# A change to a kernel

A Trainium2 kernel in raw Bass. Each change is traced through the code before it is run; then its result is given, and at the end why.

## The inputs

From the reference program:

~~~python
D_MODEL = 1024
BATCH = 1
SEQ = 256
DEPTH = 2
N_MIXERS = 2
N_MLA_LAYERS = (DEPTH + 1) // 2
N_SB_LAYERS = DEPTH // 2
BLOCK_Q = 128
EPS = 1e-6
MLA_HEADS = 8
MLA_Q_LORA = 384
MLA_KV_LORA = 256
MLA_NOPE = 128
MLA_ROPE = 64
MLA_V = 128
ROPE_THETA = 10000.0
POS_OFFSET_MAX = 4096
SB_HEADS = 8
SB_HEAD_DIM = D_MODEL // SB_HEADS
MEM_LEN = 256
MEM_HEADS = 4
MEM_HEAD_DIM = 128
D_FF = 4 * D_MODEL
NEG_BIG = -1e30
N_A_LAYERS = DEPTH // 2
N_B_LAYERS = DEPTH - N_A_LAYERS
ALPHA = (2.0 * DEPTH) ** 0.25
BETA = (8.0 * DEPTH) ** -0.25
LN_EPS = 1e-5
NEG_INF = -1e30
RET_HEADS = 4
RET_QK_DIM = D_MODEL // RET_HEADS
RET_V_DIM = 2 * D_MODEL // RET_HEADS
RET_CHUNK = 128
RET_IN = 2 * RET_HEADS * RET_QK_DIM + 2 * RET_HEADS * RET_V_DIM
NSA_HEADS = 16
NSA_GROUPS = 4
NSA_REP = NSA_HEADS // NSA_GROUPS
NSA_HEAD_DIM = D_MODEL // NSA_HEADS
N_BRANCH = 3
CMP_STRIDE = 16
CMP_LEN = 2 * CMP_STRIDE
CMP_HIDDEN = 256
SLC_BLOCK = 64
SLC_TOPK = 16
WINDOW = 512
Q_BLOCK = 128
def setup_inputs(seed=0):
    out = dict(first_inputs(seed))
    for name, value in second_inputs(seed + 1).items():
        if name != "x":
            out[name + "_2"] = value
    return out
def setup_inputs(seed=0):
    import zlib
    import numpy as np
    out = dict(_drawn_inputs(seed))
    spreads = {}
    factors = {'norm_mix': 3.725,
     'norm_cross': 8.0,
     'norm_mem': 7.554,
     'mla_g_q': 8.0,
     'mla_g_kv': 5.909,
     'ada_b_2': 3.32,
     'kv_ada_b_2': 29.213,
     'cmp_pe_2': 8.0,
     'cmp_b1_2': 62.566}
    for name, (base, spread) in spreads.items():
        noise = np.random.default_rng([zlib.crc32(name.encode()), seed]).standard_normal(out[name].shape)
        drawn = base * np.exp(spread * noise) if base else spread * noise
        out[name] = jnp.asarray(drawn.astype(out[name].dtype))
    for name, factor in factors.items():
        out[name] = (out[name] * factor).astype(out[name].dtype)
    return out
~~~

## The kernel

This version passes the check below. Parts that the changes do not touch are left out, as marked.

~~~python
import concourse.bass as bass
import numpy as np
from concourse import mybir
from contextlib import ExitStack
F32 = mybir.dt.float32
F32R = mybir.dt.float32r
I32 = mybir.dt.int32
U32 = mybir.dt.uint32
ALU = mybir.AluOpType
ACT = mybir.ActivationFunctionType
AX_X = mybir.AxisListType.X
P = 128
D = 1024
C = D // P
T = 256
TB = T // P
# ... lines 17 to 20 left out
MLA_H, Q_LORA, KV_LORA, NOPE, ROPE = 8, 384, 256, 128, 64
QC, KVC = Q_LORA // P, KV_LORA // P
SB_H, XA_H, HD = 8, 4, 128
RET_H, RET_DK, RET_DV = 4, 256, 512
NSA_H, NSA_G, NSA_D = 16, 4, 64
CMP_STRIDE, CMP_LEN, CMP_HID = 16, 32, 256
N_CMP = T // CMP_STRIDE - 1
# ... lines 28 to 32 left out
MASKED = -1e30
# ... lines 34 to 37 left out
    (1, 80, "c_2"), (2, 0, "ada_b_2"),
]
# ... lines 40 to 50 stand in the diff
UNITS = first_units()
MODS = DEPTH * 48 + 16
# ... lines 53 to 62 left out
def shape_constants():
    f = np.float32
    part = np.arange(P)
    eye = np.eye(P, dtype=f)
# ... lines 67 to 74 stand in the diff
    cmp_one = cmp_open.astype(f).reshape(P, -1)
    inv_freq = (f(ROPE_THETA) ** (-np.arange(0, ROPE, 2, dtype=f) / f(ROPE))).astype(f)
    inv_col = inv_freq[(part % ROPE) % (ROPE // 2)][:, None]
# ... lines 78 to 80 left out
    half = np.zeros((ROPE, ROPE), f)
# ... lines 82 to 84 left out
    rot = np.zeros((P, P), f)
    rot[:ROPE, :ROPE] = rot[ROPE:, ROPE:] = half
    twice = np.zeros((P, P), f)
    twice[:ROPE] = np.concatenate([np.eye(ROPE, dtype=f)] * 2, axis=1)
    rot_twice = np.zeros((P, P), f)
    rot_twice[:ROPE] = np.concatenate([half] * 2, axis=1)
    first = np.concatenate([strict, rot, twice, rot_twice], axis=1)
# ... lines 92 to 99 left out
        decay.append(np.concatenate([near, far, near], axis=1) * RET_DK ** -0.5)
# ... lines 101 to 106 left out
    def up(self, k=1):
        self.n += k
        return self.n
def build(nc, I, out):
    with ExitStack() as ctx:
        def sb(name, shape, dt=F32):
            return ctx.enter_context(nc.sbuf_tensor(name, shape, dt))
        def sem(name):
            return ctx.enter_context(nc.semaphore(name))
# ... lines 116 to 120 left out
        tile_ring = sb("tile_ring", [P, RING, D])
        w_high = sb("w_high", [P, 2, D], F32R)
        w_low = sb("w_low", [P, 2, D], F32R)
# ... lines 124 to 129 stand in the diff
        mods = sb("mods", [P, MODS + 3 * C])
        shifts = mods[:, MODS:]
        cmp_w2 = sb("cmp_w2", [P, 2, 2, NSA_D])
# ... lines 133 to 139 left out
        small = sb("small", [P, 64])
        arena = sb("arena", [P, P * T])
        ps = ctx.enter_context(nc.psum_tensor("ps", [P, 8, 512], F32))
        at = 0
        def const(n):
            nonlocal at
# ... lines 146 to 152 stand in the diff
        V_MIX, V_CROSS, V_MEM, V_MLP, V_FINAL = 0, 16, 32, 48, 64
# ... lines 154 to 158 left out
        def region(start):
            pos = [start]
            def take(*dims):
                n = int(np.prod(dims))
                ap = arena[:, pos[0]:pos[0] + n]
                pos[0] += n
                assert pos[0] <= P * T
                if len(dims) == 2:
                    ap = ap.rearrange("p (a b) -> p a b", b=dims[1])
                if len(dims) == 3:
                    ap = ap.rearrange("p (a b c) -> p a b c", b=dims[1], c=dims[2])
                return ap
            take.pos = pos
            return take
        mem = region(0)
        prob = mem(3, TB * T)
        fail = mem(2, TB * T)
        cum = mem(TB * T)
        probT = mem(2, 2 * T)
        QK = mem(2 * C, T)
        QT, KT = QK[:, 0:C, :], QK[:, C:2 * C, :]
        VT = mem(TB, D)
        oT = mem(16, T)
        sq = mem(16, T)
# ... lines 183 to 190 stand in the diff
        lat = mem(6, T)
# ... lines 192 to 202 left out
        mem = region(shared_end)
# ... lines 204 to 209 left out
        mem = region(shared_end)
        raw = mem(2, NSA_G, T)
        blk = mem(2, CMP_LEN // 2, NSA_G * N_CMP)
        b1_row = mem(2, CMP_HID)[0:1, :, :]
        hid_rows = mem(2, CMP_HID)[0:NSA_G * N_CMP, :, :]
# ... lines 215 to 220 stand in the diff
        gates = arena[:, :].rearrange("p (i t) -> p i t", t=T)
        mem = region(P * T // 2)
# ... lines 223 to 242 left out
        unit_done = sem("unit_done")
        unit_taken = sem("unit_taken")
        operand_ready = sem("operand_ready")
        dve_step = sem("dve_step")
        act_step = sem("act_step")
# ... lines 248 to 263 left out
        scores_taken = sem("scores_taken")
        exp_asked = sem("exp_asked")
        exp_done = sem("exp_done")
        tail_ready = sem("tail_ready")
        probs_ready = sem("probs_ready")
        probs_turned = sem("probs_turned")
        turned_taken = sem("turned_taken")
        out_done = sem("out_done")
        out_taken = sem("out_taken")
        hidden_ready = sem("hidden_ready")
# ... lines 274 to 279 stand in the diff
        keys_loaded = sem("keys_loaded")
# ... lines 281 to 294 left out
        def turned(b):
            return ps[:, (6, 3)[b % 2], :]
        def bank(u):
            return ps[:, u % BANKS, :]
        def bank2(u, n=T):
            return ps[:, u % BANKS, 0:2 * n].rearrange("p (a t) -> p a t", t=n)
        block = ctx.enter_context(nc.Block())
        @block.sync
        def _(sp):
# ... lines 304 to 306 left out
            freed = [None] * RING
# ... lines 308 to 482 left out
            def issue_q(i, s):
                src = w_in[:, :, 512 * (i // 2):512 * (i // 2) + 512].rearrange("p c (e n) -> p c e n", e=2)
                dst = ring[:, s, :].rearrange("p (c r e d) -> p c r e d", r=2, e=2, d=NSA_D)
                for r in range(2):
                    for e in range(2):
                        col = P * (i % 2) + NSA_D * r
                        sp.dma_start(dst[:, :, r, e, :], src[:, :, e, col:col + NSA_D]).then_inc(loaded[s], 16)
            panels(4, issue_q, by_unit())
            units.up(4)
            def issue_gate(i, s):
                sp.dma_start(ring[:, s, 0:C * 48].rearrange("p (c n) -> p c n", n=48),
                             w_in[:, :, D:D + 48]).then_inc(loaded[s], 16)
            panels(1, issue_gate, by_unit())
            units.up(1)
            w_o = I["nsa_w_o_2"][0].rearrange("(p2 e r d) n -> p2 e d r n", e=2, r=4, d=NSA_D)
            def issue_wo(i, s):
                for e in range(2):
                    sp.dma_start(ring[e * NSA_D:(e + 1) * NSA_D, s, :].rearrange("p (c n) -> p c n", n=D),
# ... lines 501 to 506 left out
            sp.wait_ge(unit_taken, units.n)
# ... lines 508 to 510 left out
        def _(pool):
# ... lines 512 to 525 left out
            for l in range(DEPTH):
# ... lines 527 to 534 left out
                wide = iota.unsqueeze(1).broadcast_to([P, 8, P])
                with pool.Fori(0, T // 16) as j:
                    for b in range(2):
                        pool.wait_ge(unit_done, j * 4 + (u0 + 2 * b - 2))
                        cols = slots[:, 1, bass.ds(j * 16 + b * 8, 8)].unsqueeze(2).broadcast_to([P, 8, P])
                        nc.gpsimd.tensor_tensor(hot_col[:, b, :, :], wide, cols, ALU.subtract).then_inc(col_diff, 1)
        @block.tensor
        def _(pe):
# ... lines 543 to 552 left out
            def open_unit():
                u = units.n
                units.up()
                if u >= BANKS:
                    pe.wait_ge(unit_taken, u - BANKS + 1)
                return u
            def all_taken():
                pe.wait_ge(unit_taken, units.n)
# ... lines 561 to 664 left out
            def open_sums(src):
# ... lines 666 to 676 stand in the diff
                    if i + 1 < n:
                        begin(i + 1)
                    if 1 <= i <= n:
                        b = items.n + i - 1
                        pe.wait_ge(probs_ready, b + 1)
                        turn(i - 1, prob[:, b % 3, :], turned(b)).then_inc(probs_turned, 1)
                    if i >= 2:
                        k, b = i - 2, items.n + i - 2
                        pe.wait_ge(turned_taken, b + 1)
                        o = outs.n + k // group
                        if k % group == 0 and o >= 1:
                            pe.wait_ge(out_taken, o)
                        mm = weigh(k, probT[:, b % 2, :], ps[:, 7, :])
                        if k % group == group - 1:
                            mm.then_inc(out_done, 1)
                items.up(n)
# ... lines 693 to 701 stand in the diff
                        mm = nc.tensor.transpose(dst[:, kb * T + b * P:kb * T + (b + 1) * P],
                                                 p[:, b * T + kb * P:b * T + (kb + 1) * P], ident)
                return mm
# ... lines 705 to 711 stand in the diff
            pe.wait_ge(rows_loaded, 16 * (len(VECTOR_ROWS) + 5))
            u = open_unit()
            for a in range(3):
                nc.tensor.transpose(bank(u)[:, a * P:(a + 1) * P], vec_rows[:, a, :], ident)
            nc.tensor.transpose(bank(u)[:, 384:384 + 2 * CMP_LEN], pe_rows[:, :],
                                ident[0:2 * CMP_LEN, 0:2 * CMP_LEN]).then_inc(unit_done, 1)
# ... lines 718 to 776 left out
            nc.tensor.matmul(bank(u)[:, T:2 * T], rot_twice[0:ROPE, :], kpe[0:ROPE, :], start=True, stop=True).then_inc(unit_done, 1)
            for i in range(4):
                u = open_unit()
                nc.tensor.matmul(bank(u)[:, 0:T], rot, qpe[:, i, :], start=True, stop=True).then_inc(unit_done, 1)
            wait_operand()
# ... lines 782 to 793 stand in the diff
            def cross_and_mlp(l):
# ... lines 795 to 800 left out
                def scores(h, dst):
# ... lines 802 to 805 left out
                def weigh(h, pT, dst):
# ... lines 807 to 823 left out
            wait_operand()
# ... lines 825 to 835 stand in the diff
            norms = Count()
# ... lines 837 to 849 left out
            def peer(l):
# ... lines 851 to 872 left out
                def turn(k, j):
# ... lines 874 to 1004 left out
            for i in range(4):
# ... lines 1006 to 1011 left out
                                              start=c == 0, stop=c == C - 1)
# ... lines 1013 to 1051 stand in the diff
            layer_norm()
            wait_operand()
# ... lines 1054 to 1060 left out
        def _(act):
            stats, items, steps, relus = Count(), Count(), Count(), Count()
            split, pairs, row_highs, opens = Count(), Count(), Count(), Count()
            A = nc.scalar.activation
            def deviation(widths, eps):
                act.wait_ge(stats_done, stats.up())
# ... lines 1067 to 1100 stand in the diff
                    act.wait_ge(unit_done, j * BANKS + (u0 + q + 1))
                    if begun or q >= 2:
                        act.wait_ge(hidden_ready, j * BANKS + (r0 + q - 1))
                    A(relu[:, q % 2, :], ps[:, (u0 + q) % BANKS, :], ACT.Relu).then_inc(unit_taken, 1)
# ... lines 1105 to 1135 left out
            def high_rows(src, count, rows0):
                n0, r0 = split.n, row_highs.n
# ... lines 1138 to 1158 left out
            A(c_wide, c_wide, ACT.Silu).then_inc(c_ready, 1)
            act.wait_ge(trig_asked, 1)
            A(cosT, trig[:, 0, :], ACT.Sin)
            A(sinT, trig[:, 1, :], ACT.Sin).then_inc(trig_ready, 1)
# ... lines 1163 to 1169 stand in the diff
            deviation([D], eps_rms)
            act.wait_ge(unit_done, UNITS["sb"] + 4)
            high_columns(8, UNITS["sb"] + 4)
            for i in range(SB_H + 1):
# ... lines 1174 to 1186 stand in the diff
            deviation([D], eps_rms)
            norms = Count()
            def layer_norm(m=None, high=False):
                n = norms.up() - 1
                for b in range(C // 2):
                    act.wait_ge(centered, n * C // 2 + b + 1)
                    pair = slice(2 * b, 2 * b + 2)
                    A(sq[:, pair, :], hT[:, pair, :], ACT.Square).then_inc(squared, 1)
# ... lines 1195 to 1253 left out
            act.wait_ge(unit_done, UNITS["retention"] + 8)
            high_columns(16, UNITS["retention"] + 8)
            act.wait_ge(unit_taken, UNITS["groups"])
            A(gT, gT, ACT.Silu).then_inc(silu_ready, 1)
# ... lines 1258 to 1262 left out
            layer_norm(M_KV)
            for c in range(2):
                act.wait_ge(panel_used, ROWS["compression"] + 2 * (c + 1))
# ... lines 1266 to 1272 stand in the diff
            layer_norm()
        @block.vector
        def _(v):
            units, steps, means, items, outs = (Count() for _ in range(5))
# ... lines 1277 to 1280 left out
            def settle(k=1):
                v.wait_ge(dve_step, steps.up(k))
            def take(count, op, n=1):
                if count >= 2 * BANKS and count % BANKS == 0:
                    u0 = units.n
                    with v.Fori(0, count // BANKS) as j:
                        for k in range(BANKS):
                            v.wait_ge(unit_done, j * BANKS + (u0 + k + 1))
                            op(j * BANKS + k, u0 + k).then_inc(unit_taken, 1)
                    units.up(count)
                else:
                    for i in range(count):
                        v.wait_ge(unit_done, units.up())
                        op(i, units.n - 1).then_inc(unit_taken, 1)
            def copy_pair(dst):
                return lambda i, u: V.tensor_copy(dst[:, bass.ds(i * 2, 2), :], bank2(u))
# ... lines 1297 to 1356 left out
            def rms_apply(dst, src, col, chunks=C):
                v.wait_ge(std_ready, stds.up())
                V.reciprocal(rstd[:, 0:T], std[:, 0:T]).then_inc(dve_step, 1)
# ... lines 1360 to 1364 left out
            def residual(panels):
                v.wait_ge(panel_used, bare.up(panels))
                for b in range(4):
                    pair = hT[:, 2 * b:2 * b + 2, :]
# ... lines 1369 to 1408 stand in the diff
            def attend(n, group, pre, post, out, lift=None):
                for i in range(n + 3):
                    if i >= 3 and (i - 3) % group == group - 1:
                        lift_out(out(i - 3))
                    if i < n:
                        pre(i)
                    if 1 <= i <= n:
                        post(i - 1)
# ... lines 1417 to 1425 stand in the diff
            V.tensor_copy(vecs[:, :], ps[:, 0, 0:384]).then_inc(unit_taken, 1)
            take(4, copy_pair(hT))
# ... lines 1428 to 1432 left out
            V.tensor_scalar(pos_f, pos_f, inv_col, None, ALU.mult).then_inc(dve_step, 1)
            settle()
            turns, wide = pe_tmp[:, 0:T], float(1.5 * 2 ** 23)
            V.tensor_scalar(turns, pos_f, float(1.0 / (2 * np.pi)), None, ALU.mult).then_inc(dve_step, 1)
            settle()
            V.tensor_scalar(turns, turns, wide, None, ALU.add).then_inc(dve_step, 1)
# ... lines 1439 to 1460 left out
            V.tensor_copy(lat[:, 4, :], ps[:, (units.n - 1) % BANKS, 0:T]).then_inc(unit_taken, 1)
            v.wait_ge(unit_taken, units.n)
            operand(V.tensor_tensor(sq[:, 0:5, :], lat[:, 0:5, :], lat[:, 0:5, :], ALU.mult))
            v.wait_ge(std_ready, stds.up())
            V.reciprocal(rstd[:, :], std[:, :]).then_inc(dve_step, 1)
            settle()
            for c in range(QC + KVC):
                a = c >= QC
                ins = V.scalar_tensor_tensor(lat[:, c, :], lat[:, c, :], vecs[:, V_GQ + c:V_GQ + c + 1],
                                             rstd[:, a * T:(a + 1) * T], ALU.mult, ALU.mult)
# ... lines 1471 to 1478 stand in the diff
                    h = 4 * i + 2 * pair
                    take(1, lambda _, u: V.tensor_copy(KT[:, h:h + 2, :], bank2(u)))
# ... lines 1481 to 1483 left out
            for i in range(5):
                v.wait_ge(unit_done, units.up())
                z = bank(units.n - 1)
                if i == 0:
                    V.tensor_tensor(kpe, z[:, 0:T], cosT, ALU.mult).then_inc(dve_step, 1)
                    V.tensor_tensor(pe_tmp[:, 0:T], z[:, T:2 * T], sinT, ALU.mult).then_inc(unit_taken, 1)
                    dst = kpe
                else:
                    dst = qpe[:, i - 1, :]
                    V.tensor_tensor(dst, dst, cosT, ALU.mult).then_inc(dve_step, 1)
                    V.tensor_tensor(pe_tmp[:, 0:T], z[:, 0:T], sinT, ALU.mult).then_inc(unit_taken, 1)
                settle()
                v.wait_ge(unit_taken, units.n)
                ins = V.tensor_tensor(dst, dst, pe_tmp[:, 0:T], ALU.add)
                if i < 4:
# ... lines 1499 to 1505 stand in the diff
                m0 = made.n
                each = a * RING
                def beside(k, j):
                    for i in range(a):
# ... lines 1510 to 1512 left out
                        V.scalar_tensor_tensor(z, z, 1.0, c_wide, ALU.mult, ALU.mult,
                                               accum_out=mods[:, bass.ds(m, 1)]).then_inc(mod_used, 1)
                return beside
            def modulations():
                v.wait_ge(mod_used, MODS)
                V.tensor_tensor(mods[:, 0:M_KV], mods[:, 0:M_KV], vecs[:, V_ADAB:V_ADAB + M_KV], ALU.add).then_inc(dve_step, 1)
# ... lines 1519 to 1533 left out
            def cross_and_mlp(l):
                square(hT[:, :, :])
# ... lines 1536 to 1543 stand in the diff
                settle()
# ... lines 1545 to 1565 left out
            take(4, copy_tokens(VT))
            operand(rms_apply(mn, memT, V_MEM + 8))
# ... lines 1568 to 1591 stand in the diff
            cross_and_mlp(1)
# ... lines 1593 to 1600 left out
            def layer_norm(g, n, panels, high=False):
                V.tensor_scalar(hT[:, :, :], hT[:, :, :], ALPHA, None, ALU.mult).then_inc(dve_step, 1)
# ... lines 1603 to 1614 left out
                for b in range(C // 2):
                    pair = hT[:, 2 * b:2 * b + 2, :]
# ... lines 1617 to 1768 left out
            for h in range(RET_H):
                own = oT[:, 4 * h:4 * h + 4, :]
# ... lines 1771 to 1794 left out
            for c in range(2):
                for g in range(NSA_G):
                    for odd in range(2):
                        half = slice(odd * NSA_D, (odd + 1) * NSA_D)
                        mine = g // 2 * 2 + (g % 2 ^ odd)
                        for part in range(2):
                            at = part * CMP_STRIDE
                            src = raw[half, c, mine, at:at + N_CMP * CMP_STRIDE].rearrange("p (n l e) -> p e l n", e=2, l=CMP_STRIDE // 2)
                            pe_term = peT[half, c, at:at + CMP_STRIDE].rearrange("p (l e) -> p e l", e=2)[:, odd, :]
                            ins = V.tensor_tensor(
                                blk[half, c, at // 2:at // 2 + CMP_STRIDE // 2, g * N_CMP:(g + 1) * N_CMP], src[:, odd, :, :],
                                pe_term.unsqueeze(2).broadcast_to([NSA_D, CMP_STRIDE // 2, N_CMP]), ALU.add)
            operand(ins)
# ... lines 1808 to 1832 stand in the diff
            operand(layer_norm(48 + 40, 3, P))
            for b in range(TB):
# ... lines 1835 to 1840 left out
def kernel(**inputs):
# ... lines 1842 to 1845 left out
    turned = [inputs["ada_w_2"][0].T, inputs["ada_w_2"][1].T, inputs["kv_ada_w_2"].T]
# ... lines 1847 to 1854 left out
~~~

## The check

Each version is built for the chip and then run in the instruction-level simulator with its race detector on. The run must end, and the outputs must be finite and agree with the reference within bounds. A version can fail by a data race, a semaphore race, a deadlock, NaN or inf, wrong values, a read of memory that it has not written, or a refusal by the build. The simulator fills memory that was never written with NaN and refuses most reads of bytes that still belong to an earlier tile.

## Change 1, to the kernel above

~~~diff
--- before.py
+++ after.py
@@ -40,11 +40,13 @@
 RING = 4
 PANEL = 2048
 BANKS = 4
+CAUSAL_SPANS = ((0, P), (P, 3 * P))
+FULL_SPANS = ((0, T), (T, 2 * T))
 def first_units():
     start, n = {}, 0
     for name, count in (("setup", 9), ("mla", 24), ("cross0", 6), ("mlp0", 16), ("sb", 12),
                         ("cross1", 6), ("mlp1", 16), ("retention", 24), ("groups", 12), ("route0", 22),
-                        ("weigh0", T // 4), ("shared", 11), ("nsa", 5), ("route1", 22), ("weigh1", T // 4)):
+                        ("weigh0", T // 4), ("shared", 11), ("nsa", 8), ("route1", 22), ("weigh1", T // 4)):
         start[name] = n
         n += count
     return start
@@ -67,8 +69,9 @@
     iota = np.broadcast_to(np.arange(P, dtype=f), (P, P))
     q = part[:, None, None] + P * np.arange(TB)[None, :, None]
     k = np.arange(T)[None, None, :]
-    causal = np.where(q >= k, 0.0, MASKED).astype(f).reshape(P, TB * T)
+    causal = np.where(q >= k, 0.0, MASKED).astype(f).reshape(P, TB * T)[:, 0:P]
     strict = np.where(q > k, 0.0, MASKED).astype(f).reshape(P, TB * T)
+    strict = np.concatenate([strict[:, 0:P], strict[:, T:2 * T]], axis=1)
     end = np.arange(N_CMP)[None, None, :] * CMP_STRIDE + CMP_LEN - 1
     cmp_open = (end <= q)
     cmp_bias = np.where(cmp_open, 0.0, MASKED).astype(f).reshape(P, -1)
@@ -124,6 +127,8 @@
         x_high = sb("x_high", [P, C, T], F32R)
         x_low = sb("x_low", [P, C, T], F32R)
         keep = sb("keep", [P, I["keep_const"].shape[1]])
+        ident_r = sb("ident_r", [P, P], F32R)
+        causal_r = sb("causal_r", [P, P], F32R)
         vecs = sb("vecs", [P, 3 * P])
         pe_rows = sb("pe_rows", [2 * CMP_LEN, 2 * NSA_D])
         peT = sb("peT", [P, 2, CMP_LEN])
@@ -146,7 +151,7 @@
             at += n
             return keep[:, at - n:at]
         ident, iota, ones, zeros = const(P), const(P), const(P), const(P)
-        causal = const(TB * T)
+        causal = const(P)
         cmp_bias, cmp_one = const(TB * N_CMP), const(TB * N_CMP)
         inv_col = const(1)
         eps_rms, eps_ln = const(1), const(1)
@@ -183,8 +188,8 @@
         shared_end = mem.pos[0]
         memT = mem(C, T)
         mn = mem(C, T)
-        first = mem(TB * T + 3 * P)
-        strict, rot, twice, rot_twice = first[:, 0:512], first[:, 512:640], first[:, 640:768], first[:, 768:896]
+        first = mem(6 * P)
+        strict, rot, twice, rot_twice = first[:, 0:3 * P], first[:, 3 * P:4 * P], first[:, 4 * P:5 * P], first[:, 5 * P:6 * P]
         pos_f, cosT, sinT, trig = mem(T), mem(T), mem(T), mem(2, T)
         qpe, kpe = mem(4, T), mem(T)
         pe_tmp = mem(2 * T)
@@ -215,6 +220,9 @@
         cmp_hid = mem(2, 2, NSA_G * N_CMP)
         kT_cmp = mem(NSA_G * N_CMP)
         v_cmp = mem(NSA_G, NSA_D)
+        pick = mem(TB, NSA_H, 32)
+        pickT = mem(NSA_G, T)
+        pick_top, pick_sum = mem(TB, NSA_H), mem(TB, NSA_H)
         kT_slc, kT_win = mem(2, T), mem(2, T)
         v_slc, v_win = mem(TB, NSA_G * NSA_D), mem(TB, NSA_G * NSA_D)
         gate = mem(TB, NSA_H * 3)
@@ -274,6 +282,11 @@
         silu_ready = sem("silu_ready")
         b1_loaded = sem("b1_loaded")
         cmp_ready = sem("cmp_ready")
+        mask_ready = sem("mask_ready")
+        pick_cleared = sem("pick_cleared")
+        pick_scored = sem("pick_scored")
+        pick_raised = sem("pick_raised")
+        pick_weighed = sem("pick_weighed")
         u_turned = sem("u_turned")
         tile_loaded = [sem(f"tile_loaded{s}") for s in range(RING)]
         tile_used = sem("tile_used")
@@ -666,11 +679,16 @@
                 for b in range(4, 8):
                     mm = nc.tensor.matmul(ps[:, b, :], zeros, src[:, 0:2, :], start=True, stop=True, skip_group_check=True)
                 mm.then_inc(sums_open, 1)
-            def attend(n, group, scores, turn, weigh):
+            def masked(mm, dst):
+                for lo in (0, 2 * P):
+                    mm = nc.tensor.matmul(dst[:, lo:lo + P], ident_r[:, :], causal_r[:, :], start=False, stop=True,
+                                          skip_group_check=True)
+                return mm
+            def attend(n, group, scores, turn, weigh, freed=(exp_done, 0)):
                 def begin(i):
                     a = items.n + i
-                    if a >= 2:
-                        pe.wait_ge(scores_taken, a - 1)
+                    if a - 1 > freed[1]:
+                        pe.wait_ge(freed[0], a - 1 - freed[1])
                     scores(i, ps[:, 4 + a % 2, :]).then_inc(scores_done, 1)
                 begin(0)
                 for i in range(n + 2):
@@ -693,9 +711,9 @@
                 outs.up(n // group)
                 pe.wait_ge(out_taken, outs.n)
             def turn_causal(k, p, dst):
-                nc.tensor.transpose(dst[:, 0:P], p[:, 0:P], ident)
-                nc.tensor.transpose(dst[:, P:T], p[:, T:T + P], ident)
-                return nc.tensor.transpose(dst[:, T + P:2 * T], p[:, T + P:2 * T], ident)
+                for lo in (0, P, 2 * P):
+                    mm = nc.tensor.transpose(dst[:, lo:lo + P], p[:, lo:lo + P], ident)
+                return mm
             def turn_full(k, p, dst):
                 for kb in range(2):
                     for b in range(TB):
@@ -705,7 +723,7 @@
             def weigh_causal(v):
                 def body(k, pT, dst):
                     nc.tensor.matmul(dst[:, 0:T], v(k, 0), pT[:, 0:T], start=True, stop=True)
-                    return nc.tensor.matmul(dst[:, P:T], v(k, 1), pT[:, T + P:2 * T], start=False, stop=True,
+                    return nc.tensor.matmul(dst[:, P:T], v(k, 1), pT[:, T:T + P], start=False, stop=True,
                                             skip_group_check=True)
                 return body
             pe.wait_ge(const_loaded, 32)
@@ -782,12 +800,14 @@
             wait_operand()
             def mla_scores(h, dst):
                 half = slice(ROPE * (h % 2), ROPE * (h % 2) + ROPE)
-                for b in range(TB):
+                for b, (lo, hi) in enumerate(CAUSAL_SPANS):
                     blk_q = slice(b * P, (b + 1) * P)
-                    nc.tensor.matmul(dst[:, b * T:(b + 1) * T], QT[:, h, blk_q], KT[:, h, :], start=True, stop=False)
-                    mm = nc.tensor.matmul(dst[:, b * T:(b + 1) * T], qpe[half, h // 2, blk_q], kpe[half, :],
-                                          start=False, stop=True)
-                return mm
+                    nc.tensor.matmul(dst[:, lo:hi], QT[:, h, blk_q], KT[:, h, 0:hi - lo], start=True, stop=False,
+                                     skip_group_check=True)
+                    mm = nc.tensor.matmul(dst[:, lo:hi], qpe[half, h // 2, blk_q], kpe[half, 0:hi - lo],
+                                          start=False, stop=True, skip_group_check=True)
+                return masked(mm, dst)
+            pe.wait_ge(mask_ready, 2)
             attend(MLA_H, 1, mla_scores, turn_causal,
                    weigh_causal(lambda h, kb: VT[:, kb, h * HD:(h + 1) * HD]))
             out_rows(4, oT)
@@ -825,11 +845,12 @@
             split_columns(8)
             all_taken()
             def sb_scores(h, dst):
-                for b in range(TB):
-                    mm = nc.tensor.matmul(dst[:, b * T:(b + 1) * T], QT[:, h, b * P:(b + 1) * P], KT[:, h, :],
+                for b, (lo, hi) in enumerate(CAUSAL_SPANS):
+                    mm = nc.tensor.matmul(dst[:, lo:hi], QT[:, h, b * P:(b + 1) * P], KT[:, h, 0:hi - lo],
                                           start=True, stop=True)
                 return mm
-            attend(SB_H, 1, sb_scores, turn_causal, weigh_causal(lambda h, kb: VT[:, kb, h * HD:(h + 1) * HD]))
+            attend(SB_H, 1, sb_scores, turn_causal, weigh_causal(lambda h, kb: VT[:, kb, h * HD:(h + 1) * HD]),
+                   freed=(scores_taken, items.n))
             split_rows(oT, C)
             cross_and_mlp(1)
             squares([range(C)])
@@ -1013,39 +1034,54 @@
                 mm.then_inc(unit_done, 1)
             stream(1, token_major(xn, 48))
             all_taken()
-            def nsa_item(i):
-                pair, e, kind = i // 6, (i // 3) % 2, i % 3
-                group = 2 * (pair // 4) + e
-                return pair, e, kind, group, slice(e * NSA_D, (e + 1) * NSA_D)
+            def place(head):
+                group = head // 4
+                pair, e = 4 * (group // 2) + head % 4, group % 2
+                return pair, group, slice(e * NSA_D, (e + 1) * NSA_D)
+            u = open_unit()
+            for b in range(TB):
+                for head in range(NSA_H):
+                    pair, g, half = place(head)
+                    at = (b * NSA_H + head) * N_CMP
+                    mm = nc.tensor.matmul(bank(u)[:, at:at + N_CMP], QT[half, pair, b * P:(b + 1) * P],
+                                          kT_cmp[half, g * N_CMP:(g + 1) * N_CMP], start=True, stop=True)
+            mm.then_inc(unit_done, 1)
+            pe.wait_ge(pick_cleared, 1)
+            pe.wait_ge(pick_weighed, 1)
+            for i in range(2):
+                u = open_unit()
+                for g in (2 * i, 2 * i + 1):
+                    for b in range(TB):
+                        at = (g % 2) * T + b * P
+                        mm = nc.tensor.transpose(bank(u)[:, at:at + P],
+                                                 pick[:, b, 4 * g:4 * g + 4, :].rearrange("p h n -> p (h n)"), ident)
+                mm.then_inc(unit_done, 1)
+            all_taken()
+            def nsa_head(i):
+                pair, e = i // 4, (i // 2) % 2
+                return 8 * (pair // 4) + 4 * e + pair % 4
             def nsa_scores(i, dst):
-                pair, e, kind, g, half = nsa_item(i)
-                for b in range(TB):
-                    if kind == 2:
-                        keys = kT_cmp[half, g * N_CMP:(g + 1) * N_CMP]
-                        o = dst[:, b * N_CMP:(b + 1) * N_CMP]
-                    else:
-                        keys = (kT_slc, kT_win)[kind][half, g // 2, :]
-                        o = dst[:, b * T:(b + 1) * T]
-                    mm = nc.tensor.matmul(o, QT[half, pair, b * P:(b + 1) * P], keys, start=True, stop=True)
+                pair, g, half = place(nsa_head(i))
+                keys = (kT_slc, kT_win)[i % 2][half, g // 2, :]
+                for b, (lo, hi) in enumerate(CAUSAL_SPANS):
+                    mm = nc.tensor.matmul(dst[:, lo:hi], QT[half, pair, b * P:(b + 1) * P], keys[:, 0:hi - lo],
+                                          start=True, stop=True, skip_group_check=True)
+                return masked(mm, dst)
+            def nsa_weigh(i, pT, dst):
+                head = nsa_head(i)
+                pair, g, half = place(head)
+                v = (v_slc, v_win)[i % 2]
+                cols = slice(g * NSA_D, (g + 1) * NSA_D)
+                nc.tensor.matmul(dst[half, 0:T], v[:, 0, cols], pT[:, 0:T], start=i % 2 == 0, stop=True,
+                                 skip_group_check=True)
+                mm = nc.tensor.matmul(dst[half, P:T], v[:, 1, cols], pT[:, T:T + P], start=False, stop=True,
+                                      skip_group_check=True)
+                if i % 2 == 1:
+                    r0 = 32 * (head % 4)
+                    mm = nc.tensor.matmul(dst[half, 0:T], v_cmp[r0:r0 + N_CMP, g, :], pickT[r0:r0 + N_CMP, g, :],
+                                          start=False, stop=True, skip_group_check=True)
                 return mm
-            def nsa_turn(i, p, dst):
-                if i % 3 != 2:
-                    return turn_causal(i, p, dst)
-                for b in range(TB):
-                    mm = nc.tensor.transpose(dst[0:N_CMP, b * P:(b + 1) * P], p[:, b * N_CMP:(b + 1) * N_CMP], ident)
-                return mm
-            def nsa_weigh(i, pT, dst):
-                pair, e, kind, g, half = nsa_item(i)
-                if kind == 2:
-                    return nc.tensor.matmul(dst[half, 0:T], v_cmp[0:N_CMP, g, :], pT[0:N_CMP, 0:T],
-                                            start=False, stop=True, skip_group_check=True)
-                v = (v_slc, v_win)[kind]
-                cols = slice(g * NSA_D, (g + 1) * NSA_D)
-                nc.tensor.matmul(dst[half, 0:T], v[:, 0, cols], pT[:, 0:T], start=kind == 0, stop=True,
-                                 skip_group_check=True)
-                return nc.tensor.matmul(dst[half, P:T], v[:, 1, cols], pT[:, T + P:2 * T], start=False, stop=True,
-                                        skip_group_check=True)
-            attend(3 * NSA_H, 6, nsa_scores, nsa_turn, nsa_weigh)
+            attend(2 * NSA_H, 4, nsa_scores, turn_causal, nsa_weigh)
             out_rows(4, oT, 2)
             layer_norm()
             peer(1)
@@ -1067,34 +1103,25 @@
                 for a, n in enumerate(widths):
                     ins = A(std[:, a * T:(a + 1) * T], ps[:, 7, a * T:(a + 1) * T], ACT.Sqrt, bias=eps, scale=1.0 / n)
                 ins.then_inc(std_ready, 1)
-            def exponentials(n, width, causal_only):
-                a0 = items.n
+            def exponentials(n, spans):
+                a0, width = items.n, spans[-1][1]
                 for i in range(n + 2):
                     if i >= 2:
-                        a, w = a0 + i - 2, width(i - 2)
+                        a = a0 + i - 2
                         act.wait_ge(probs_turned, a + 1)
-                        dst, src = probT[:, a % 2, :], turned(a)
-                        if w != T:
-                            ins = A(dst[0:w, 0:T], src[0:w, 0:T], ACT.Copy)
-                        elif causal_only:
-                            A(dst[:, 0:T], src[:, 0:T], ACT.Copy)
-                            ins = A(dst[:, T + P:2 * T], src[:, T + P:2 * T], ACT.Copy)
-                        else:
-                            ins = A(dst, src, ACT.Copy)
-                        ins.then_inc(turned_taken, 1)
+                        A(probT[:, a % 2, 0:width], turned(a)[:, 0:width], ACT.Copy).then_inc(turned_taken, 1)
                     if i < n:
                         a = a0 + i
                         act.wait_ge(exp_asked, a + 1)
-                        w = width(i)
-                        for b in range(TB):
-                            p = prob[:, a % 3, b * w:(b + 1) * w]
-                            ins = A(p, p, ACT.Exp, bias=small[:, 4 * (a % 2) + b:4 * (a % 2) + b + 1],
+                        for b, (lo, hi) in enumerate(spans):
+                            ins = A(prob[:, a % 3, lo:hi], ps[:, 4 + a % 2, lo:hi], ACT.Exp,
+                                    bias=small[:, 4 * (a % 2) + b:4 * (a % 2) + b + 1],
                                     accum_out=small[:, 4 * (a % 2) + 2 + b:4 * (a % 2) + 3 + b])
                         ins.then_inc(exp_done, 1)
                 items.up(n)
             def cross_and_mlp(l, u0, rows0):
                 deviation([D], eps_rms)
-                exponentials(XA_H, lambda i: T, False)
+                exponentials(XA_H, FULL_SPANS)
                 deviation([D], eps_rms)
                 r0 = relus.n
                 def relu_of(q, j, begun):
@@ -1163,7 +1190,9 @@
             deviation([D], eps_rms)
             deviation([Q_LORA, KV_LORA], eps_rms)
             deviation([D], eps_rms)
-            exponentials(MLA_H, lambda i: T, True)
+            A(ident_r[:, :], ident, ACT.Copy).then_inc(mask_ready, 1)
+            A(causal_r[:, :], causal, ACT.Copy).then_inc(mask_ready, 1)
+            exponentials(MLA_H, CAUSAL_SPANS)
             opens.up()
             cross_and_mlp(0, UNITS["mlp0"], ROWS["mlp0"])
             deviation([D], eps_rms)
@@ -1174,13 +1203,14 @@
                 if i < SB_H:
                     a = items.n + i
                     act.wait_ge(exp_asked, a + 1)
-                    A(fail[:, a % 2, :], fail[:, a % 2, :], ACT.Exp).then_inc(act_step, 1)
+                    f = fail[:, a % 2, 0:3 * P]
+                    A(f, f, ACT.Exp).then_inc(act_step, 1)
                     act.wait_ge(act_step, steps.up())
-                    A(fail[:, a % 2, :], fail[:, a % 2, :], ACT.Ln, bias=1.0).then_inc(exp_done, 1)
+                    A(f, f, ACT.Ln, bias=1.0).then_inc(exp_done, 1)
                 if i >= 1:
                     a = items.n + i - 1
                     act.wait_ge(tail_ready, i)
-                    A(prob[:, a % 3, :], prob[:, a % 3, :], ACT.Exp).then_inc(probs_ready, 1)
+                    A(prob[:, a % 3, 0:3 * P], prob[:, a % 3, 0:3 * P], ACT.Exp).then_inc(probs_ready, 1)
             items.up(SB_H)
             high_rows(oT, C, ROWS["sb"])
             cross_and_mlp(1, UNITS["mlp1"], ROWS["mlp1"])
@@ -1266,7 +1296,9 @@
                 A(hid_rows[:, c, :], ps[0:NSA_G * N_CMP, 4 + c, 0:CMP_HID], ACT.Gelu_apprx_tanh).then_inc(cmp_ready, 1)
             act.wait_ge(unit_taken, UNITS["route1"])
             A(gate, gate, ACT.Sigmoid).then_inc(silu_ready, 1)
-            exponentials(3 * NSA_H, lambda i: N_CMP if i % 3 == 2 else T, True)
+            act.wait_ge(pick_scored, 1)
+            A(pick[:, :, :, 0:N_CMP], pick[:, :, :, 0:N_CMP], ACT.Exp).then_inc(pick_raised, 1)
+            exponentials(2 * NSA_H, CAUSAL_SPANS)
             opens.up()
             layer_norm(48 + 24, high=True)
             peer(1)
@@ -1369,40 +1401,31 @@
                     ins = V.tensor_tensor(pair, ps[:, 4 + b, :].rearrange("p (a t) -> p a t", t=T), pair, ALU.add)
                 ins.then_inc(dve_step, 1)
                 settle()
-            def soft_pre(i, scale, bias, w=T):
+            def soft_pre(i, spans):
                 a = items.n + i
-                p = prob[:, a % 3, 0:TB * w]
                 v.wait_ge(scores_done, a + 1)
-                src = ps[:, 4 + a % 2, 0:TB * w]
-                if bias is None:
-                    V.tensor_scalar(p, src, scale, None, ALU.mult).then_inc(scores_taken, 1)
-                else:
-                    V.scalar_tensor_tensor(p, src, scale, bias, ALU.mult, ALU.add).then_inc(scores_taken, 1)
-                v.wait_ge(scores_taken, a + 1)
-                top = small[:, 16 + 2 * (a % 2):18 + 2 * (a % 2)]
-                V.tensor_reduce(top, p.rearrange("p (b k) -> p b k", k=w), AX_X, ALU.max).then_inc(dve_step, 1)
-                settle()
-                V.tensor_scalar(small[:, 4 * (a % 2):4 * (a % 2) + 2], top, -1.0, None, ALU.mult).then_inc(exp_asked, 1)
-            def soft_post(i, w=T, gates_of=None, one=None):
+                for b, (lo, hi) in enumerate(spans):
+                    at = 4 * (a % 2) + b
+                    ins = V.tensor_reduce(small[:, at:at + 1], ps[:, 4 + a % 2, lo:hi], AX_X, ALU.max, negate=True)
+                ins.then_inc(exp_asked, 1)
+            def soft_post(i, spans, gates_of=None):
                 b = items.n + i
-                p = prob[:, b % 3, 0:TB * w].rearrange("p (b k) -> p b k", k=w)
                 v.wait_ge(exp_done, b + 1)
                 total = small[:, 4 * (b % 2) + 2:4 * (b % 2) + 4]
                 inv = small[:, 20 + 2 * (b % 2):22 + 2 * (b % 2)]
-                if one is not None:
-                    V.tensor_tensor(p, p, one.rearrange("p (b k) -> p b k", k=w), ALU.mult)
                 V.reciprocal(inv, total).then_inc(dve_step, 1)
                 settle()
-                if gates_of is not None:
-                    V.tensor_tensor(inv, inv, gates_of, ALU.mult).then_inc(dve_step, 1)
-                    settle()
-                V.tensor_tensor(p, p, inv.unsqueeze(2).broadcast_to([P, TB, w]), ALU.mult).then_inc(probs_ready, 1)
+                for a, (lo, hi) in enumerate(spans):
+                    p = prob[:, b % 3, lo:hi]
+                    if gates_of is None:
+                        ins = V.tensor_scalar(p, p, inv[:, a:a + 1], None, ALU.mult)
+                    else:
+                        ins = V.tensor_scalar(p, p, inv[:, a:a + 1], gates_of(a), ALU.mult, ALU.mult)
+                ins.then_inc(probs_ready, 1)
             def lift_turned(i):
                 b = items.n + i
                 v.wait_ge(probs_turned, b + 1)
-                dst, src = probT[:, b % 2, :], turned(b)
-                V.tensor_copy(dst[:, 0:T], src[:, 0:T])
-                V.tensor_copy(dst[:, T + P:2 * T], src[:, T + P:2 * T]).then_inc(turned_taken, 1)
+                V.tensor_copy(probT[:, b % 2, 0:3 * P], turned(b)[:, 0:3 * P]).then_inc(turned_taken, 1)
             def lift_out(dst):
                 v.wait_ge(out_done, outs.up())
                 V.tensor_copy(dst, ps[:, 7, 0:T]).then_inc(out_taken, 1)
@@ -1417,9 +1440,11 @@
                     if lift and 2 <= i < n + 2:
                         lift(i - 2)
                 items.up(n)
-            def softmax_heads(n, scale, bias):
-                attend(n, 1, lambda i: soft_pre(i, scale, bias), soft_post,
+            def softmax_heads(n, spans):
+                attend(n, 1, lambda i: soft_pre(i, spans), lambda i: soft_post(i, spans),
                        lambda i: oT[:, i, :])
+            def scaled_pair(dst, scale):
+                return lambda i, u: V.tensor_scalar(dst[:, bass.ds(i * 2, 2), :], bank2(u), scale, None, ALU.mult)
             v.wait_ge(unit_done, units.up())
             V.tensor_copy(peT[:, :, :],
                           ps[:, 0, 384:384 + 2 * CMP_LEN].rearrange("p (c l) -> p c l", l=CMP_LEN))
@@ -1471,8 +1496,9 @@
             operand(ins)
             square(memT, C)
             for i in range(4):
-                take(1, lambda _, u: V.tensor_copy(QT[:, 2 * i:2 * i + 2, :], bank2(u)))
-                take(1, lambda _, u: V.tensor_copy(qpe[:, i, :], bank(u)[:, 0:T]))
+                scale = float((NOPE + ROPE) ** -0.5)
+                take(1, lambda _, u: V.tensor_scalar(QT[:, 2 * i:2 * i + 2, :], bank2(u), scale, None, ALU.mult))
+                take(1, lambda _, u: V.tensor_scalar(qpe[:, i, :], bank(u)[:, 0:T], scale, None, ALU.mult))
             operand(rms_apply(mn, memT, V_MEM))
             for i in range(2):
                 for pair in range(2):
@@ -1499,7 +1525,7 @@
                     ins.then_inc(dve_step, 1)
                     settle()
             operand(ins)
-            softmax_heads(MLA_H, float((NOPE + ROPE) ** -0.5), causal)
+            softmax_heads(MLA_H, CAUSAL_SPANS)
             residual(4)
             made = Count()
             def modulation(a):
@@ -1536,8 +1562,8 @@
                 take(2, copy_pair(KT))
                 operand(rms_apply(xn, hT, V_CROSS + 8 * l))
                 take(2, copy_tokens(VT))
-                take(2, copy_pair(QT))
-                softmax_heads(XA_H, float(HD ** -0.5), None)
+                take(2, scaled_pair(QT, float(HD ** -0.5)))
+                softmax_heads(XA_H, FULL_SPANS)
                 residual(2)
                 square(hT[:, :, :])
                 rms_apply(whole_x, hT, V_MLP + 8 * l).then_inc(dve_step, 1)
@@ -1568,24 +1594,24 @@
             low_columns(8, lambda i, u: V.tensor_copy(QK[:, bass.ds(i * 2, 2), :], bank2(u)))
             def sb_pre(i):
                 a = items.n + i
-                p = prob[:, a % 3, :]
+                p = prob[:, a % 3, 0:3 * P]
                 v.wait_ge(scores_done, a + 1)
-                V.scalar_tensor_tensor(p, ps[:, 4 + a % 2, :], float(HD ** -0.5), strict,
+                V.scalar_tensor_tensor(p, ps[:, 4 + a % 2, 0:3 * P], float(HD ** -0.5), strict,
                                        ALU.mult, ALU.add).then_inc(scores_taken, 1)
-                v.wait_ge(scores_taken, a + 1)
-                V.scalar_tensor_tensor(fail[:, a % 2, :], p, -1.0, p, ALU.mult, ALU.min).then_inc(exp_asked, 1)
+                v.wait_ge(scores_taken, i + 1)
+                V.scalar_tensor_tensor(fail[:, a % 2, 0:3 * P], p, -1.0, p, ALU.mult, ALU.min).then_inc(exp_asked, 1)
             def sb_post(i):
                 a = items.n + i
-                p, f = prob[:, a % 3, :], fail[:, a % 2, :]
+                p, f = prob[:, a % 3, 0:3 * P], fail[:, a % 2, 0:3 * P]
                 v.wait_ge(exp_done, a + 1)
                 V.scalar_tensor_tensor(f, p, 0.0, f, ALU.max, ALU.add).then_inc(dve_step, 1)
                 settle()
-                for b in range(TB):
-                    ins = V.tensor_tensor_scan(cum[:, b * T:(b + 1) * T][:, ::-1], ones[:, 0:1].broadcast_to([P, T]),
-                                               f[:, b * T:(b + 1) * T][:, ::-1], 0.0, ALU.mult, ALU.subtract)
+                for lo, hi in CAUSAL_SPANS:
+                    ins = V.tensor_tensor_scan(cum[:, lo:hi][:, ::-1], ones[:, 0:1].broadcast_to([P, hi - lo]),
+                                               f[:, lo:hi][:, ::-1], 0.0, ALU.mult, ALU.subtract)
                 ins.then_inc(dve_step, 1)
                 settle()
-                V.tensor_tensor(p, p, cum, ALU.add).then_inc(tail_ready, 1)
+                V.tensor_tensor(p, p, cum[:, 0:3 * P], ALU.add).then_inc(tail_ready, 1)
             attend(SB_H, 1, sb_pre, sb_post, lambda i: oT[:, i, :], lift_turned)
             low_rows(oT, C)
             residual(C)
@@ -1808,25 +1834,47 @@
             bare.up(4)
             take(1, lambda i, u: V.tensor_copy(cmp_hid, bank(u)[:, 0:4 * NSA_G * N_CMP].rearrange("p (c f n) -> p c f n", c=2, f=2)))
             take(1, lambda i, u: V.tensor_copy(kT_cmp, bank(u)[:, 0:NSA_G * N_CMP]))
-            take(1, lambda i, u: V.tensor_copy(v_cmp[0:N_CMP, :, :],
-                                               ps[0:N_CMP, u % BANKS, 0:NSA_G * NSA_D].rearrange("p (g d) -> p g d", d=NSA_D)))
+            def lift_values(i, u):
+                src = ps[0:N_CMP, u % BANKS, 0:NSA_G * NSA_D].rearrange("p (g d) -> p g d", d=NSA_D)
+                for r0 in range(0, P, 32):
+                    ins = V.tensor_copy(v_cmp[r0:r0 + N_CMP, :, :], src)
+                return ins
+            take(1, lift_values)
+            V.memset(pick, 0.0).then_inc(pick_cleared, 1)
+            v.wait_ge(pick_cleared, 1)
             operand(modulate(48))
-            take(4, copy_pair(QT))
+            take(4, scaled_pair(QT, float(NSA_D ** -0.5)))
             take(1, lambda i, u: V.tensor_copy(gate, bank2(u, 48)))
+            wide = [P, TB, NSA_H, N_CMP]
+            slot = pick[:, :, :, 0:N_CMP]
+            v.wait_ge(unit_done, units.up())
+            V.tensor_tensor(slot, bank(units.n - 1)[:, 0:TB * NSA_H * N_CMP].rearrange("p (b h n) -> p b h n", b=TB, n=N_CMP),
+                            cmp_bias.rearrange("p (b n) -> p b n", n=N_CMP).unsqueeze(2).broadcast_to(wide),
+                            ALU.add).then_inc(unit_taken, 1)
+            v.wait_ge(unit_taken, units.n)
+            V.tensor_reduce(pick_top, slot, AX_X, ALU.max).then_inc(dve_step, 1)
+            settle()
+            V.tensor_tensor(slot, slot, pick_top.unsqueeze(3).broadcast_to(wide), ALU.subtract).then_inc(pick_scored, 1)
+            v.wait_ge(pick_raised, 1)
+            V.tensor_reduce(pick_sum, slot, AX_X, ALU.add).then_inc(dve_step, 1)
+            settle()
+            V.reciprocal(pick_sum, pick_sum).then_inc(dve_step, 1)
             v.wait_ge(silu_ready, silus.up())
-            scale = float(NSA_D ** -0.5)
-            def nsa_pre(i):
-                if i % 3 == 2:
-                    soft_pre(i, scale, cmp_bias, N_CMP)
-                else:
-                    soft_pre(i, scale, causal)
+            settle()
+            V.tensor_tensor(pick_sum, pick_sum, gate.rearrange("p b (h k) -> p b h k", k=3)[:, :, :, 0],
+                            ALU.mult).then_inc(dve_step, 1)
+            settle()
+            open_rows = cmp_one.rearrange("p (b n) -> p b n", n=N_CMP)[:, :, 0:1].broadcast_to([P, TB, NSA_H])
+            V.tensor_tensor(pick_sum, pick_sum, open_rows, ALU.mult).then_inc(dve_step, 1)
+            settle()
+            V.tensor_tensor(slot, slot, pick_sum.unsqueeze(3).broadcast_to(wide), ALU.mult).then_inc(pick_weighed, 1)
+            take(2, copy_pair(pickT))
             def nsa_post(k):
-                pair, e, kind = k // 6, (k // 3) % 2, k % 3
+                pair, e = k // 4, (k // 2) % 2
                 head = 8 * (pair // 4) + 4 * e + pair % 4
-                branch = (1, 2, 0)[kind]
-                small_kind = kind == 2
-                soft_post(k, N_CMP if small_kind else T, gate[:, :, 3 * head + branch], cmp_one if small_kind else None)
-            attend(3 * NSA_H, 6, nsa_pre, nsa_post, lambda k: oT[:, k // 6, :])
+                at = 3 * head + 1 + k % 2
+                soft_post(k, CAUSAL_SPANS, lambda b: gate[:, b, at:at + 1])
+            attend(2 * NSA_H, 4, lambda i: soft_pre(i, CAUSAL_SPANS), nsa_post, lambda k: oT[:, k // 4, :])
             layer_norm(48 + 16, 2, 4, high=True).then_inc(dve_step, 1)
             settle()
             peer(1)
~~~

### Trace

1. The diff, hunk by hunk.
 - Constants: `CAUSAL_SPANS` (0:128, 128:384) and `FULL_SPANS`; `"nsa"` in `first_units` goes from 5 to 8 units.
 - `shape_constants`: `causal` shrinks to 128 columns, `strict` to 384.
 - SBUF: `ident_r`, `causal_r`; const `causal` and region `first` shrink; `pick`, `pickT`, `pick_top`, `pick_sum` join the arena.
 - Semaphores: `mask_ready`, `pick_cleared`, `pick_scored`, `pick_raised`, `pick_weighed`.
 - PE: `masked`, `attend(freed=...)`, packed `turn_causal` and `weigh_causal`, spans in MLA and SB scores, one compressed-score unit plus two transpose units in NSA, `nsa_weigh` on `pickT`.
 - ACT: `exponentials` reads scores from PSUM banks 4 and 5; mask copies; one Exp over `pick`.
 - DVE: `soft_pre`, `soft_post`, scaled queries, spans in SB, the `pick` softmax, four copies of `v_cmp`.

2. Space. `ident_r` and `causal_r` add 1024 bytes per partition; `keep` loses 384 fp32, 1536 bytes, so tensors outside the arena shrink. In the arena the new slices take 1024 + 1024 + 64 words. An assert would catch an excess.

3. Does the mask reach the right columns, and is it written first? Block 0 occupies 0:128 and block 1 128:384 with keys 0 to 255. `masked` adds at 0:128 and 256:384, both diagonals. `start=False` follows matmuls that wrote those columns. In MLA block 1 the first matmul uses `start=True`, which by the Trainium skill's PSUM page clears bits over the whole bank, but block 0 is then complete except for the mask. Does the mask on block 0 then overwrite instead of adding? The skill says a cleared bit makes the next such matmul overwrite, so on the chip's rule block 0's 0:128 has its bit cleared by block 1's start, and the later mask at 0:128 with `start=False` would replace the score with 0 or -1e30. Block 1's own columns keep their bits.

4. Testing that by hand for MLA, h=0. `dst[:, 0:128]` start, then accumulate; bits set on 0:128. `dst[:, 128:384]` `start=True`: the zero region is the whole 2 KiB bank over four quadrants, so bits of 0:128 clear while data stay. Next, `masked` at lo=0 finds bit 0 and overwrites: scores for the first 128 queries become the bare mask. lo=256 finds bit 1 and adds. `nsa_scores` has the same order: two `start=True` spans, then the mask. The printed flags thus give uniform attention in the first query block, if the flag `start` maps to `first_mm` with that region. That is a finite wrong value, visible only in a final comparison.

5. Bank reuse in `attend`. `begin` waits `exp_done >= a - 1` when a-1 > 0. For a=2 that is 1: item 0's Exp, which reads bank 4, is complete, and it followed `exp_asked`, raised after DVE's max. For SB, `freed=(scores_taken, items.n)` with items.n = 8 + 4 = 12: a=14 waits `scores_taken >= 1`, matching DVE's `scores_taken, i + 1` now that `soft_pre` no longer increments it. Cross1 at a=20 waits `exp_done >= 19`; SB brought it to 20. Closed.

6. `prob` and `small`. ACT's Exp of item a writes `prob[a%3]`, last read by the transpose of a-3. Before it, at the same trip, ACT waited `probs_turned >= a - 1` from a stage's third item on, beyond the a-2 needed. The bias slot of item a is rewritten by DVE only after `scores_done >= a + 1`, which PE raised after `exp_done >= a - 1`. The orders hold.

7. `mask_ready` goes to 2 by ACT's two copies and PE waits for 2 before MLA scores; `ident` and `causal` were loaded with `keep`. Both copies precede `exponentials`, so ACT does not hold itself there.

8. Unit table. Starts: setup 0, mla 9, cross0 33, mlp0 39, sb 55, cross1 67, mlp1 73, retention 89, groups 113, route0 125, weigh0 147, shared 211, nsa 222. Before, route1 was 227; now it is 230. NSA units: four for QT, one for the gate (222 to 226), then 227 for compressed scores, 228 and 229 for `pick` transposes. Eight, so the table agrees with PE.

9. Who uses `UNITS["route1"]`? ACT: `act.wait_ge(unit_taken, UNITS["route1"])`, then `A(gate, gate, ACT.Sigmoid).then_inc(silu_ready, 1)`, then `act.wait_ge(pick_scored, 1)` and the Exp with `pick_raised`. The line is unchanged in the diff, yet its value is now 230. Can `unit_taken` reach 230 before ACT goes on? In the former version 227 was both needed by the gate and the most that could be taken before attention, so the table is exact there.

10. Following DVE: `take(4, scaled_pair(QT, ...))` brings `unit_taken` to 226, the gate copy to 227, the score add to 228. It raises `pick_scored`, then stops at `v.wait_ge(pick_raised, 1)`. `take(2, copy_pair(pickT))`, which would give 229 and 230, stands after `pick_weighed`.

11. Following PE: unit 227 is issued, `pick_cleared` is met, then `pe.wait_ge(pick_weighed, 1)` blocks; units 228 and 229 open only afterwards. ACT sits at 228 of 230, so `pick_raised` never comes. ACT waits for DVE's takes, DVE for ACT's Exp, PE for DVE. No other engine can take those units, since they are not yet opened. The cycle holds on every schedule.

12. Remaining places. `v_cmp` copies at 0, 32, 64, 96 match rows 32*h + n of `pickT`, and `memset` fills the padding before the transpose. Those come after the stall.

13. Weighing: step 4's overwrite would yield finite wrong values seen only at the end of a run, while step 11 prevents the run from ending. The forecast is a hang at the NSA stage, with ACT waiting for `unit_taken` 230 while the count stays at 228.

Verdict before the run: it deadlocks (chance of passing: 2 in 100).

### Result

The version failed with a data race.

~~~text
PsumBankConflict: PSUM bank conflict (core 0): PE WRITE(ps) and the earlier PE WRITE(ps) both use PSUM bank 3, partitions 0-31, and nothing orders them: the earlier instruction is PE instruction #14013 and engine PE is only synchronized with PE instructions through #14009. PSUM collision: two Tensor Engine matmuls from different row tiles (stationary operands at SBUF partitions 0 and 64, tiling mode 64x128) write the same PSUM bank quadrant (partitions 0-127 and 0-127) without ordering. The PE array runs different row tiles of one tiling mode concurrently; on trn2 this is NRT error 1004 (PSUM_COLLISION) at 4 or more fp32 columns per matmul and silently wrong sums at 1-2 columns.
Prior Instruction I-5715 :  PE Matmult out=[dt.float32@ps_set+1581:[[4096, 128], [1, 15]]] in=[dt.float32@arena_set+23664:[[32768, 64], [1, 15]], dt.float32@arena_set+4864:[[32768, 64], [1, 128]]] start_tensor_calc=True stop_tensor_calc=True tile_size=(64, 128) tile_position=(0, 0) 
Current Instruction I-5716 :  PE Matmult out=[dt.float32@ps_set+1596:[[4096, 128], [1, 15]]] in=[dt.float32@arena_set+2120831:[[32768, 64], [1, 15]], dt.float32@arena_set+2101248:[[32768, 64], [1, 128]]] start_tensor_calc=True stop_tensor_calc=True tile_size=(64, 128) tile_position=(64, 0) 
~~~

## Trying a fix

The two instructions write bank 3, unit 227: 1581 is 1536 + 3 * 15, head 3, stationary half 0; 1596 is 1536 + 4 * 15, head 4, half 64. The change's compressed-score loop switches halves every four heads without a wait; the synchronization quoted ends at #14009, before #14013. Each switch must wait for the earlier half. Taking one half over both query blocks leaves one switch, ordered by one semaphore; a bank per half would alter DVE's layout. At NSA scores and weighing, `exp_done` or `out_taken` already separates differing halves or row tiles per bank.

Two unmasked faults are mended too. Steps 9 to 11 hold: ACT needs 227 takes, not 230. Steps 3 and 4 hold: block 1's start clears block 0's bits, so block 0's mask is to come before that start.

~~~diff
--- before.py
+++ after.py
@@ -285,4 +285,5 @@
         mask_ready = sem("mask_ready")
         pick_cleared = sem("pick_cleared")
+        pick_half = sem("pick_half")
         pick_scored = sem("pick_scored")
         pick_raised = sem("pick_raised")
@@ -680,9 +681,7 @@
                     mm = nc.tensor.matmul(ps[:, b, :], zeros, src[:, 0:2, :], start=True, stop=True, skip_group_check=True)
                 mm.then_inc(sums_open, 1)
-            def masked(mm, dst):
-                for lo in (0, 2 * P):
-                    mm = nc.tensor.matmul(dst[:, lo:lo + P], ident_r[:, :], causal_r[:, :], start=False, stop=True,
-                                          skip_group_check=True)
-                return mm
+            def masked(dst, hi):
+                return nc.tensor.matmul(dst[:, hi - P:hi], ident_r[:, :], causal_r[:, :], start=False, stop=True,
+                                        skip_group_check=True)
             def attend(n, group, scores, turn, weigh, freed=(exp_done, 0)):
                 def begin(i):
@@ -805,7 +804,8 @@
                     nc.tensor.matmul(dst[:, lo:hi], QT[:, h, blk_q], KT[:, h, 0:hi - lo], start=True, stop=False,
                                      skip_group_check=True)
-                    mm = nc.tensor.matmul(dst[:, lo:hi], qpe[half, h // 2, blk_q], kpe[half, 0:hi - lo],
-                                          start=False, stop=True, skip_group_check=True)
-                return masked(mm, dst)
+                    nc.tensor.matmul(dst[:, lo:hi], qpe[half, h // 2, blk_q], kpe[half, 0:hi - lo],
+                                     start=False, stop=True, skip_group_check=True)
+                    mm = masked(dst, hi)
+                return mm
             pe.wait_ge(mask_ready, 2)
             attend(MLA_H, 1, mla_scores, turn_causal,
@@ -1040,10 +1040,16 @@
                 return pair, group, slice(e * NSA_D, (e + 1) * NSA_D)
             u = open_unit()
-            for b in range(TB):
-                for head in range(NSA_H):
-                    pair, g, half = place(head)
-                    at = (b * NSA_H + head) * N_CMP
-                    mm = nc.tensor.matmul(bank(u)[:, at:at + N_CMP], QT[half, pair, b * P:(b + 1) * P],
-                                          kT_cmp[half, g * N_CMP:(g + 1) * N_CMP], start=True, stop=True)
+            for e in range(2):
+                for b in range(TB):
+                    for head in range(NSA_H):
+                        pair, g, half = place(head)
+                        if g % 2 != e:
+                            continue
+                        at = (b * NSA_H + head) * N_CMP
+                        mm = nc.tensor.matmul(bank(u)[:, at:at + N_CMP], QT[half, pair, b * P:(b + 1) * P],
+                                              kT_cmp[half, g * N_CMP:(g + 1) * N_CMP], start=True, stop=True)
+                if e == 0:
+                    mm.then_inc(pick_half, 1)
+                    pe.wait_ge(pick_half, 1)
             mm.then_inc(unit_done, 1)
             pe.wait_ge(pick_cleared, 1)
@@ -1065,7 +1071,8 @@
                 keys = (kT_slc, kT_win)[i % 2][half, g // 2, :]
                 for b, (lo, hi) in enumerate(CAUSAL_SPANS):
-                    mm = nc.tensor.matmul(dst[:, lo:hi], QT[half, pair, b * P:(b + 1) * P], keys[:, 0:hi - lo],
-                                          start=True, stop=True, skip_group_check=True)
-                return masked(mm, dst)
+                    nc.tensor.matmul(dst[:, lo:hi], QT[half, pair, b * P:(b + 1) * P], keys[:, 0:hi - lo],
+                                     start=True, stop=True, skip_group_check=True)
+                    mm = masked(dst, hi)
+                return mm
             def nsa_weigh(i, pT, dst):
                 head = nsa_head(i)
@@ -1295,5 +1302,5 @@
                 act.wait_ge(panel_used, ROWS["compression"] + 2 * (c + 1))
                 A(hid_rows[:, c, :], ps[0:NSA_G * N_CMP, 4 + c, 0:CMP_HID], ACT.Gelu_apprx_tanh).then_inc(cmp_ready, 1)
-            act.wait_ge(unit_taken, UNITS["route1"])
+            act.wait_ge(unit_taken, UNITS["nsa"] + 5)
             A(gate, gate, ACT.Sigmoid).then_inc(silu_ready, 1)
             act.wait_ge(pick_scored, 1)
~~~

`pick_half` is raised by the last matmul of the first half and waited for before the second, so bank 3 never sees both row tiles unordered. The column layout and the eight units stay. ACT passes at 222 + 5 = 227, and each mask now meets set bits. New risks are one more semaphore and whatever the NSA stage after the first stop still hides, such as a race or a value fault in left-out lines; a pass is more likely than not. Chance of passing: 77 in 100.

The patched version failed with a data race.

~~~text
RaceCondition: Single-core race (core 0)
WRITE(arena) without proper synchronization with prior op READ(arena) that updates stored to 16, but this WRITE only waited on stored >= 0. The prior op is SDMA packets on HWDGE queue of SP (qSPDynamicHW) engines 0,1,2,3,4,5,6,7,8,9,10,11,12,13,14,15 (#865 on engine 0).
Prior Instruction I-1130 :  SP DMACopy wait:S[unit_taken]>=317 out=[dt.float32@out_set:[[1024, 128], [131072, 2], [1, 1024]]] in=[dt.float32@arena_set+10240:[[32768, 128], [1024, 2], [1, 1024]]] queue=qSPDynamicHW mode=Copy oob_is_err=True cce_op=AluOpType.bypass single_packet=False ant_dge_precooked=True  update:S[stored]+=16
Current Instruction I-13957 : DVE TensorCopy wait:S[unit_done]>=318 out=[dt.float32@arena_set+10752:[[32768, 128], [1, 512]]] in=[dt.float32@ps_set+512:[[4096, 128], [1, 512]]]  update:S[unit_taken]++1
~~~

### A second try, on top of the first

The first patch held as far as the run shows: the bank 3 conflict is gone, and execution passed the NSA gate wait and reached the output. Another fault now shows. The table puts route1 at 230, weigh1 at 252 and its end at 316. The current DVE copy waits for `unit_done` 318, so it is the second output unit and writes arena 10752. The earlier SP store reads two rows of 1024 from 10240, which four copies of 512 fill, ending at 320. It waits for `unit_taken` 317 only, exactly 3 short. SP's own NSA counting is still `units.up(4)` and `units.up(1)`, five units, while change 1 made the stage eight. SP must count the score unit and the two transpose units; doing it after the gate panel likely corrects every later SP wait too.

~~~diff
--- before.py
+++ after.py
@@ -508,5 +508,5 @@
                              w_in[:, :, D:D + 48]).then_inc(loaded[s], 16)
             panels(1, issue_gate, by_unit())
-            units.up(1)
+            units.up(4)
             w_o = I["nsa_w_o_2"][0].rearrange("(p2 e r d) n -> p2 e d r n", e=2, r=4, d=NSA_D)
             def issue_wo(i, s):
~~~

SP now counts eight NSA units, so its store waits for 317 + 3 = 320 takes, and the last DVE copy precedes the read. The gate panel is still released by its own unit, since the addition follows it. DVE's takes reach 320 without the store, so no cycle is added by it. A left-out wait that reads `units.n` differently, or a wrong value at the final comparison, remains possible. Chance of passing: 88 in 100.

The patched version passed the check.

The run confirms that the patched version meets the check; it was not run on a chip. Both races are cured: `pick_half` orders the row tiles, and `units.up(4)` makes SP's count match the eight NSA units. The change's design stays. That four copies fill the stored range rests on left-out output lines. The mask hunks and the `UNITS["nsa"] + 5` wait were not tested alone. The printed lines show no further place to mend.

## Why change 1 failed

The rule is in the message and in the Trainium skill's PSUM page: different row tiles may not write one bank at the same time, and software must order them. Disjoint columns do not help. Before the change each `nsa_scores` item used one `half` in its own bank, which was reused only after `scores_taken`.

The second fault has its own rule. A wait for at least a count covers only the units included in that count, so every engine that keeps its own `units` must add what a stage now opens. Before the change SP's four and one matched the five NSA units, and its last wait covered every output copy. Afterwards it let the store start while DVE still had copies to write.

A chip would be harmed by the first fault: the page reports error 1004 at four or more columns, and here there are 15.

The trace in hindsight. Step 12 went wrong. It called the remaining places downstream, and the trace never checked the row tiles of the score loop, `kT_cmp[half, g * N_CMP:(g + 1) * N_CMP]` into `bank(u)[:, at:at + N_CMP]`. Its closing sentence is also false for two of the places it lists: DVE runs `take(1, lift_values)` and `V.memset(pick, 0.0)` before `take(4, scaled_pair(QT, float(NSA_D ** -0.5)))`, so before the stall. Running `place` for heads 3 and 4 gives row tiles 0 and 64 in one bank.

Step 8 compared the table with PE and stopped there. SP keeps its own count, and its unchanged `units.up(4)` and `units.up(1)` after the NSA panels were the place to look.

Step 13 ranked the stall first, but unit 227 is issued before DVE can raise `unit_taken` to 228. The stall in steps 9 to 11 is sound by the printed counts, and step 4's mask overwrite follows from the zero-region rule. Neither was seen in a run.

To carry over. When a change packs many heads' matmuls into one PSUM bank, check the start partition of each stationary operand: operands in different row tiles of one tiling mode, here at partitions 0 and 64, whose outputs share a quadrant need separate banks, a wait or an explicit drain, even with disjoint columns. When it also adds units to a stage, recount them on every engine that keeps a count, including the one that issues the DMAs.
